# Streaming conformer layer: gated depthwise-convolution block followed by windowed attention block

A Trainium2 kernel in Tile, and a series of changes to it. Each change is traced through the code, then its result is given.

The kernel takes the prompt in blocks of `TA` = 512 rows, two blocks to a pair, with a short sample processed beside block `SAMP_AT`. For each pair a Python loop walks the 48 slots of `order(p)`; a slot projects one group of 128 columns on the tensor engine into a PSUM tile of tag "mm" and finishes it with a sigmoid, a gating step or a Silu. The 31-tap convolution of each column group is queued in two parts: scalar-engine products that GpSimd adds into `pacc`, and taps on the vector engine, both emitted by `pump` against a credit per slot. `sched` hangs the loads, norms and transposes of the next blocks on slot numbers. Data dependences order the engines, and the slots of the tags `big` (6), `quad` (8), "mm" (3) and "tr" (2) bound what can be live at once.

## The inputs

The reference program's inputs, by name, type and shape:

~~~text
x_prompt: float32 [1, 4096, 1024]
x_sample: float32 [1, 64, 1024]
state_conv: float32 [1, 1, 30, 1024]
cache_k: float32 [1, 128, 2, 64]
cache_v: float32 [1, 128, 2, 64]
a_pre_g: float32 [1, 1024]
a_w_in: float32 [1, 1024, 3072]
a_b_in: float32 [1, 3072]
a_w_dw: float32 [1, 31, 1024]
a_b_dw: float32 [1, 1024]
a_ln_g: float32 [1, 1024]
a_ln_b: float32 [1, 1024]
a_w_out: float32 [1, 1024, 1024]
a_b_out: float32 [1, 1024]
a_post_g: float32 [1, 1024]
kv_g: float32 [1024]
w_kv: float32 [1024, 256]
b_pre_g: float32 [1, 1024]
b_w_in: float32 [1, 1024, 2048]
b_sinks: float32 [1, 16]
b_w_out: float32 [1, 1024, 1024]
b_post_g: float32 [1, 1024]
~~~

## The kernel

This version passes the check below. Parts that the changes do not touch are left out, as marked.

~~~python
from collections import deque
from contextlib import ExitStack
import numpy as np
import concourse.bass as bass
import concourse.tile as tile
from concourse import mybir
from concourse.masks import make_identity
from concourse._compat import with_exitstack
F16 = mybir.dt.float16
F32 = mybir.dt.float32
AF = mybir.ActivationFunctionType
ALU = mybir.AluOpType
PSUM = bass.MemoryType.PSUM
DRAM = bass.MemoryType.DRAM
P = 128
D = 1024
KB = D // P
G4 = P // 4
GF = D // 4
W31 = 31
HALO = W31 - 1
CH = 64
NH = 16
HD = 64
WIN = 128
EPS = 1e-6
SX = 16.0
SW = 64.0
SP = SX * SW
SQ = 4.0
SN = 512.0
TA = 512
TB = 256
KH = KB // 2
HN = 512
NSLOT = 13
POOL_TAPS = 11
SPLIT_FIRST = ("ps_gl_0_0", "ps_a_0_0", "ps_gl_1_0", "ps_a_1_0")
END_F = 0.7
SAMP_AT = 2
TC = 2 * TA
HALVES = 2
EARLY = 10
Y_SB = 10
LA_LAST = {36: -6, 39: -5, 43: -4}
LA_TAIL = ((), (-3,), (), (-2,), (), (-1,), (), ())
OA_TAIL = (1, 1, 1, 1, 1, 1, 1, 1)
LA_ORDER = (
# ... lines 49 to 51 left out
EARLY_D = 5.0
TAIL_D = 0.5
TAIL_P = 5.2
EARLY_P = 10.0
PER = 9.7
SHARE = (0.2, 0.1, 0.2, 0.1, 0.2, 0.2)
G_AT = 2
R_DW, R_DWB, R_LG, R_LB, R_BIN, R_HIST = 0, 31, 32, 33, 34, 37
NROW = R_HIST + HALO
# ... lines 61 to 66 left out
):
    nc = tc.nc
    x_p = ins["x_prompt"][0]
    x_s = ins["x_sample"][0]
    y_p, y_s, cv_p, cv_s, ck_p, cvv_p, ck_s, cvv_s = outs
    y_p, y_s = y_p[0], y_s[0]
    SEQ = x_p.shape[0]
    NS = x_s.shape[0]
    NT = SEQ + NS
    cpool = ctx.enter_context(tc.tile_pool(name="const", bufs=1))
    wpool = ctx.enter_context(tc.tile_pool(name="weights", bufs=1))
    dpool = ctx.enter_context(tc.tile_pool(name="scratch", bufs=1, space=DRAM))
    pst = ctx.enter_context(tc.tile_pool(name="ps", bufs=2, space=PSUM))
    def ps_mm(shape, name):
        return pst.tile(shape, F32, tag="mm", name=name, bufs=3)
    pcv, pacc = {}, {}
    def ps_cv(shape, name):
        return pcv["pool"].tile(shape, F32, tag="cv", name=name)
    def ps_s2(shape, name):
        return pst.tile(shape, F32, tag="s2", name=name, bufs=1)
    def blocks(sizes):
        out = []
        t = 0
        for n in sizes:
            out.append((t, n, x_p, y_p, t, False))
            t += n
        assert t == SEQ
        return out, (SEQ, NS, x_s, y_s, 0, True)
    ident = cpool.tile([P, P], F32, name="ident")
    make_identity(nc, ident)
    neghalf = cpool.tile([P, 1], F32, name="neghalf")
    nc.gpsimd.memset(neghalf, -0.5)
    gsc = cpool.tile([P, 3, KB], F32, name="gsc")
    fold = cpool.tile([P, P], F32, name="fold")
    c_scr = dpool.tile([KB, P, NT], F32, name="c_scr")
    g_scr = dpool.tile([KB, P, NT], F32, name="g_scr")
    u_scr = dpool.tile([KB, P, HALO + CH], F32, name="u_scr")
    x1_scr = dpool.tile([NT, D], F32, name="x1_scr")
    def slot(shape, dt, name):
        return wpool.tile(shape, dt, tag="w", name=name, bufs=NSLOT)
    class Weight:
        def __init__(self, name):
            self.t = [[slot([P, 2, KH, HN], F16, f"{name}_{k}{n}") for n in range(2)] for k in range(2)]
        def at(self, z, kb, c0, cn):
            return self.t[kb // KH][c0 // HN][:, z, kb % KH, c0 % HN : c0 % HN + cn]
    class Narrow:
        def __init__(self, name):
            self.t = slot([P, 2, KB, 2 * P], F16, name)
        def at(self, z, kb, c0, cn):
            return self.t[:, z, kb, c0 : c0 + cn]
    w_a = Weight("w_a")
    w_gl = Weight("w_gl")
    w_gt = Weight("w_gt")
    def split_weight(dst, src, st, kbs, c0, cn, dc0, gain, pool_hi=False, now=True, quads=False):
        if quads:
            src_v = src.rearrange("(g kb c) n -> g c kb n", g=4, c=G4)
# ... lines 123 to 144 left out
    def rstd_of(pool, ssq, np_, mul, add, name):
        r = pool.tile([P, 1], F32, tag="rr", name=name, bufs=6)
# ... lines 147 to 150 left out
        return r
    def mm3(out, wts, mov, low_last=False):
        n = len(wts)
        if low_last:
# ... lines 155 to 174 left out
    def transpose_x(xh, n, hi, lo, half, name):
        ps = pst.tile([P, 4, P], F32, tag="tr", name=f"pst_{name}_{half}")
# ... lines 177 to 182 left out
    wk = ctx.enter_context(tc.tile_pool(name="wk", bufs=1))
    tn = ctx.enter_context(tc.tile_pool(name="tiny", bufs=1))
    sm = main_w.enter_context(tc.tile_pool(name="sm", bufs=2))
    ones = sm.tile([P, P], F32, tag="ones", name="ones", bufs=1)
    nc.gpsimd.memset(ones, 1.0 / D)
    pt = sm.tile([P, KB, NROW], F32, tag="pt", name="pt", bufs=1)
    wdw = pt[:, :, R_DW : R_DW + W31]
    def big(shape, dt, name):
        return wk.tile(shape, dt, tag="big", name=name, bufs=6)
    def quad(shape, dt, name):
        return wk.tile(shape, dt, tag="quad", name=name, bufs=8)
    ltiles = [(i * P, P, x_p, i * P) for i in range(SEQ // P)]
    ltiles.append((SEQ, NS, x_s, 0))
    def column_sum(src, n, name):
        s4 = sm.tile([P, 4, P], F32, tag="s4", name=f"s4_{name}", bufs=2)
# ... lines 198 to 201 left out
    L = [dict(t=t) for t in ltiles]
    def ln_load(ti):
        t0, n, _, _ = L[ti]["t"]
        L[ti]["c"] = c = quad([P, KB, P], F32, f"c_{ti}")
        nc.sync.dma_start(out=c[:, :, :n], in_=c_scr[:, :, t0 : t0 + n].rearrange("k p t -> p k t"))
    def ln_loadg(ti):
        t0, n, _, _ = L[ti]["t"]
        L[ti]["g"] = g = (big if ti < 2 else quad)([P, KB, P], F32, f"g_{ti}")
        nc.sync.dma_start(out=g[:, :, :n], in_=g_scr[:, :, t0 : t0 + n].rearrange("k p t -> p k t"))
    def ln_sum1(ti):
        n = L[ti]["t"][1]
        L[ti]["s1"] = column_sum(L[ti]["c"], n, f"mu_{ti}")
    def ln_mean(ti):
        n = L[ti]["t"][1]
        L[ti]["mu"] = mu = pst.tile([P, 512], F32, tag="tr", name=f"mu_{ti}")
        nc.tensor.matmul(mu[:, :n], ones, L[ti]["s1"], start=True, stop=True)
# ... lines 218 to 231 left out
    def ln_var(ti):
# ... lines 233 to 235 left out
        r = sm.tile([P, 1], F32, tag="lnr", name=f"lnr_{ti}")
        nc.vector.tensor_scalar(r[:n], var[:n], scalar1=EPS, scalar2=None, op0=ALU.add)
        nc.gpsimd.tensor_tensor(out=r[:n], in0=r[:n], in1=neghalf[:n], op=ALU.pow)
        L[ti]["dg"] = dg = sm.tile([P, P], F32, tag="dg", name=f"dg_{ti}")
# ... lines 240 to 242 left out
    def ln_bcast(ti):
        n = L[ti]["t"][1]
        L[ti]["rb"] = rb = ps_s2([P, 512], f"rb_{ti}")
        nc.tensor.matmul(rb[:, :n], ones[:n, :], L[ti]["dg"][:n, :n], start=True, stop=True)
# ... lines 247 to 272 left out
        def go(name, k):
            if name in fns and 0 <= k < len(L):
                fns[name](k)
# ... lines 276 to 283 left out
    def pl_tile(tag, name):
        if rowv["early"] is None:
            return rowv["pool"].tile([P, D], F32, tag=tag, name=name)
# ... lines 287 to 296 left out
        def run(ti):
            t0, n, xsrc, s0 = L[ti]["t"]
            hl = L[ti]["hl"]
            if h == 0:
                L[ti]["x"] = x = pl_tile("x", f"xr_{ti}")
                nc.sync.dma_start(out=x[:n], in_=xsrc[s0 : s0 + n, :])
            wts = [(hl[:, 0, kb, :n], hl[:, 1, kb, :n]) for kb in range(KB)]
            def mov(g):
                return [(w_oa.at(0, kb, g * HN, HN), w_oa.at(1, kb, g * HN, HN)) for kb in range(KB)]
            if n < P:
                if h == 0:
                    p0, p1 = ps_mm([P, 512], f"psy_{ti}_0"), ps_cv([P, 512], f"psy_{ti}_1")
                    mm3_pair(p0[:n], p1[n : 2 * n], wts, mov(0), mov(1))
                    L[ti]["ps"] = p0[:n], p1[n : 2 * n]
                    L[ti]["dst"] = p0[:n], p1[:n]
                return
            ps = (ps_cv if h and pcv else ps_mm)([P, 512], f"psy_{ti}_{h}")
            mm3(ps, wts, mov(h), True)
            L[ti]["ps"] = L[ti]["dst"] = L[ti].get("ps", ()) + (ps,)
        return run
    def y_add(ti):
        n = L[ti]["t"][1]
        dst = L[ti]["dst"]
        ssq = tn.tile([P, 2], F32, tag="ssqy", name=f"sy_{ti}", bufs=4)
# ... lines 321 to 329 left out
        for h in range(2):
            hs = slice(h * 512, h * 512 + 512)
            nc.vector.tensor_tensor(out=dst[h], in0=dst[h], in1=rowv["pga"][:n, hs], op=ALU.mult)
    def y_out(ti):
        t0, n, _, _ = L[ti]["t"]
        x = L[ti]["x"]
        for h in range(2):
            hs = slice(h * 512, h * 512 + 512)
            nc.vector.scalar_tensor_tensor(
                out=x[:n, hs], in0=L[ti]["dst"][h], scalar=L[ti]["r"][:n, 0:1], in1=x[:n, hs],
                op0=ALU.mult, op1=ALU.add,
            )
        nc.sync.dma_start(out=x1_scr[t0 : t0 + n, :], in_=x[:n])
    def y_add_sb(ti):
# ... lines 344 to 349 left out
        ssq = tn.tile([P, 1], F32, tag="ssqy", name=f"sy_{ti}", bufs=4)
# ... lines 351 to 354 left out
    def y_out_sb(ti):
        t0, n, _, _ = L[ti]["t"]
        y, x = L[ti]["y"], L[ti]["x"]
        nc.vector.scalar_tensor_tensor(
            out=y[:n], in0=y[:n], scalar=L[ti]["r"][:n, 0:1], in1=rowv["pga"][:n], op0=ALU.mult, op1=ALU.mult
        )
        nc.gpsimd.tensor_tensor(out=x[:n], in0=x[:n], in1=y[:n], op=ALU.add)
        nc.sync.dma_start(out=x1_scr[t0 : t0 + n, :], in_=x[:n])
    la_fns.update(
        half0=out_half(0), half1=out_half(1),
        yadd=lambda ti: (y_add_sb if ti < Y_SB else y_add)(ti),
        yout=lambda ti: (y_out_sb if ti < Y_SB else y_out)(ti),
    )
    with ExitStack() as ph:
        pa = ph.enter_context(tc.tile_pool(name="pa", bufs=2, reuse_waits="tile"))
        pac = pacc["pool"] = ph.enter_context(tc.tile_pool(name="pac", bufs=1, space=PSUM))
        ba = pa.tile([P, KB], F32, tag="ba", name="ba", bufs=1)
        halo_p = pa.tile([P, KB, HALO], F32, tag="halo_p", name="halo_p", bufs=1)
        halo_s = pt[:, :, R_HIST : R_HIST + HALO]
        sizes = [TA] * (SEQ // TA)
        bl, sb = blocks(sizes)
        bl.append(sb)
        SB = len(bl) - 1
        def in_jobs(b):
            t0, T, xsrc, _, s0, samp = bl[b]
            hT = []
            def alloc():
                if samp:
                    hs = sm.tile([P, 4 * 4, NS], F16, tag="s4", name="hT_s", bufs=2)
                    hT.extend(hs[:, 4 * q : 4 * q + 4, :] for q in range(4))
                else:
                    hT.extend((big if b % 3 == 1 else quad)([P, 4, TA], F16, f"hT_{b}_{q}") for q in range(4))
            def mk(i):
                n = min(P, T - i * P)
                box = {}
                tk = slice(i * P, i * P + n)
                def load():
                    if b == 1:
                        tag = ("pacc", "pacc", "cout", "prod")[i]
                        box["x"] = pa.tile([P, TC], F32, tag=tag, name=f"x_{b}_{i}", bufs=1 + (i < 2))
                    else:
                        box["x"] = big([P, D], F32, f"x_{b}_{i}")
                    nc.sync.dma_start(out=box["x"][:n], in_=xsrc[s0 + i * P : s0 + i * P + n, :])
                def norm():
                    ssq = tn.tile([P, 1], F32, tag="ssqx", name=f"ssq_{b}_{i}", bufs=4)
                    junk = pa.tile([P, D], F16, tag="sig", name=f"junk_{b}_{i}")
                    nc.scalar.activation(junk[:n], box["x"][:n], AF.Square, scale=1.0 / SX, accum_out=ssq[:n])
                    box["r"] = rstd_of(tn, ssq[:n], n, 1.0 / D, EPS / (SX * SX), f"r_{b}_{i}")
                def scale():
                    x = box["x"][:n]
                    if b == 0:
                        nc.vector.tensor_scalar_mul(x, x, box["r"][:n, 0:1])
                    else:
                        nc.scalar.activation(x, x, AF.Copy, scale=box["r"][:n, 0:1])
                def tr(half):
                    def run():
                        if not hT:
                            alloc()
                        transpose_x(box["x"], n, hT[half][:, :, tk], hT[2 + half][:, :, tk], half, f"a{b}_{i}")
                    return run
                return load, norm, (scale, tr(0), tr(1))
            loads, norms, trs = zip(*(mk(i) for i in range((T + P - 1) // P)))
            return hT, loads, norms, trs
        hT, loads, norms, trs = in_jobs(0)
        apg = big([1, D], F32, "apg")
        nc.sync.dma_start(out=apg, in_=ins["a_pre_g"])
        loads[0]()
        ps = pst.tile([P, 4, P], F32, tag="tr", name="pst_apg")
# ... lines 423 to 426 left out
        def load_params():
            rows = quad([NROW, D], F32, "rows")
            def row(r, n, src):
                nc.sync.dma_start(out=rows[r : r + n, :], in_=src)
            row(R_BIN, 3, ins["a_b_in"][0].rearrange("(r n) -> r n", r=3))
            row(R_DW, W31, ins["a_w_dw"][0])
            row(R_DWB, 1, ins["a_b_dw"])
            row(R_LG, 1, ins["a_ln_g"])
            row(R_LB, 1, ins["a_ln_b"])
            row(R_HIST, HALO, ins["state_conv"][0, 0])
            for half in range(2):
                ps = pst.tile([P, 4, P], F32, tag="tr", name=f"pst_rows_{half}")
                for k in range(4):
                    kb = half * 4 + k
                    nc.tensor.transpose(
                        ps[:, k, :NROW], rows[:NROW, kb * P : (kb + 1) * P], ident[:NROW, :NROW]
                    )
                nc.vector.tensor_copy(pt[:, half * 4 : half * 4 + 4, :], ps[:, :, :NROW])
            nc.vector.tensor_scalar_mul(ba, pt[:, :, R_BIN], SP)
            nc.vector.tensor_scalar_mul(wdw, wdw, 1.0 / SP)
            nc.vector.tensor_scalar_mul(halo_s, halo_s, SP)
        def load_gains():
            rows = big([G4, 4 * G4], F32, "gains")
            gr = rows[:, 0 : 2 * G4]
            nc.sync.dma_start(out=gr[:, :G4], in_=ins["kv_g"].rearrange("(q c) -> q c", c=G4))
            nc.sync.dma_start(out=gr[:, G4:], in_=ins["b_pre_g"][0].rearrange("(q c) -> q c", c=G4))
            gt = rows[:, 2 * G4 : 4 * G4]
            nc.vector.transpose(gt, gr)
            gt = gt.rearrange("c (i g b) -> c i g b", i=2, g=4)
            for g in range(4):
                nc.vector.tensor_scalar_mul(gsc[g * G4 : g * G4 + G4, 1:3, :], gt[:, :, g, :], SW)
        a_w = ins["a_w_in"][0]
        def load_wa(dst, base, c0, cn):
            step = 1024 // cn
            for k0 in range(0, KB, step):
                st = big([P, step, cn], F32, "wst")
                split_weight(dst, a_w, st, list(range(k0, k0 + step)), base + c0, cn, c0, 0, True)
        def fetch_wa(dst, base, c0, cn):
            st = quad([P, KB, cn], F32, "wst")
            return split_weight(dst, a_w, st, list(range(KB)), base + c0, cn, c0, 0, True, False)
        def proj(hT, w, col, T, name):
            ps = ps_mm([P, TA], name)
            o = ps[:, :T]
            wts = [(w.at(0, kb, col, P), w.at(1, kb, col, P)) for kb in range(KB)]
            step = P * 2 if name in SPLIT_FIRST else T
            for c0 in range(0, T, step):
                cs = slice(c0, c0 + step)
                mov = [(hT[kb // 4][:, kb % 4, cs], hT[2 + kb // 4][:, kb % 4, cs]) for kb in range(KB)]
                mm3(ps[:, cs], wts, mov)
            return o
        def state_out(dst, halos):
            st = big([HALO, D], F32, "st_out")
            for half in range(2):
                ps = pst.tile([P, 4, P], F32, tag="tr", name=f"pst_st_{half}")
                for k in range(4):
                    nc.tensor.transpose(ps[:HALO, k, :], halos[:, half * 4 + k, :], ident)
                nc.scalar.activation(
                    st[:, half * 512 : half * 512 + 512],
                    ps[:HALO].rearrange("p a b -> p (a b)"),
                    AF.Copy,
                    scale=1.0 / SP,
                )
            nc.sync.dma_start(out=dst, in_=st)
        dq, pq = deque(), deque()
        credit = {"d": 0.0, "p": 0.0}
        clock = {"slot": 0, "pacc": 0, "u": 0, "prod": 0}
        prods = slot([P, 2, TC], F32, "prods")
        LAG = 2
        def conv_jobs(b, j, u, o, T, last):
            t0 = bl[2 * b][0] + o
            cd = (T + 124) / 960.0
            cp = (2.5 * T + 190) / 1200.0
            box = {}
            def prod(k):
                def run():
                    if k == 0:
                        while clock["pacc"] >= 2:
                            force()
                        clock["pacc"] += 1
                        box["pacc"] = pa.tile([P, TC], F32, tag="pacc", name=f"pacc_{b}_{j}")
                    if k == 0:
                        dst = box["pacc"]
                    else:
                        clock["prod"] += 1
                        z = clock["prod"] % 3
                        dst = prods[:, z] if z < 2 else pa.tile([P, TC], F32, tag="prod", name=f"pr_{b}_{j}_{k}", bufs=1)
                    nc.scalar.activation(
                        dst[:, :T],
                        u[:, o + k : o + k + T],
                        AF.Identity,
                        scale=wdw[:, j, k : k + 1],
                        bias=pt[:, j, R_DWB : R_DWB + 1] if k == 0 else 0.0,
                    )
                    pacc = box["pacc"]
                    if k > 0:
                        nc.gpsimd.tensor_tensor(out=pacc[:, :T], in0=pacc[:, :T], in1=dst[:, :T], op=ALU.add)
                    if k == POOL_TAPS - 1:
                        box["ready"] = clock["slot"] + LAG
                return run
            def seed():
                box["acc"] = pac.tile([P, TC], F32, tag="acc", name=f"acc_{b}_{j}")
                k = POOL_TAPS
                nc.scalar.activation(
                    box["acc"][:, :T], u[:, o + k : o + k + T], AF.Identity, scale=wdw[:, j, k : k + 1], bias=0.0
                )
            def tap(k):
                def run():
                    acc = box["acc"]
                    nc.vector.scalar_tensor_tensor(
                        out=acc[:, :T], in0=u[:, o + k : o + k + T], scalar=wdw[:, j, k : k + 1], in1=acc[:, :T],
                        op0=ALU.mult, op1=ALU.add,
                    )
                return run
            def join():
                clock["pacc"] -= 1
                clock["u"] -= last
                out = pa.tile([P, TC], F32, tag="cout", name=f"c_{b}_{j}", bufs=1)
                nc.vector.tensor_tensor(out=out[:, :T], in0=box["acc"][:, :T], in1=box["pacc"][:, :T], op=ALU.add)
                nc.sync.dma_start(out=c_scr[j, :, t0 : t0 + T], in_=out[:, :T])
            for k in range(POOL_TAPS):
                pq.append((cp if k else 0.0, prod(k), None))
            dq.append((0.0, seed, None))
            for k in range(POOL_TAPS + 1, W31):
                dq.append((cd, tap(k), None))
            dq.append((cd, join, box))
        def conv_s_steps(half):
            box = {}
            ks = slice(4 * half, 4 * half + 4)
            def load():
                us = box["us"] = sm.tile([P, 4, HALO + CH], F32, tag="s4", name=f"us_{half}", bufs=2)
                nc.sync.dma_start(out=us, in_=u_scr[ks].rearrange("k p t -> p k t"))
                box["acc"] = ps_s2([P, 4, CH], f"acc_s{half}")
            def tap(k):
                def run():
                    pr = sm.tile([P, 4, CH], F32, tag="s4", name=f"prs_{half}_{k}", bufs=2)
                    nc.gpsimd.tensor_tensor(
                        out=pr, in0=box["us"][:, :, k : k + CH],
                        in1=wdw[:, ks, k : k + 1].to_broadcast([P, 4, CH]), op=ALU.mult,
                    )
                    acc = box["acc"]
                    last = k == W31 - 1
                    dst = pr if last else acc
                    src = acc if k else pt[:, ks, R_DWB : R_DWB + 1].to_broadcast([P, 4, CH])
                    nc.vector.tensor_tensor(out=dst, in0=src, in1=pr, op=ALU.add)
                    if last:
                        nc.sync.dma_start(out=c_scr[ks, :, SEQ : SEQ + CH].rearrange("k p t -> p k t"), in_=dst)
                return run
            return [load] + [tap(k) for k in range(W31)]
        def pump(q, key, amount):
            credit[key] += amount
            while q and credit[key] > 0:
                cost, run, box = q[0]
                if box is not None and box.get("ready", 1 << 30) > clock["slot"]:
                    break
                q.popleft()
# ... lines 582 to 584 left out
        def force():
            cost, run, box = dq[0]
            if box is not None and box.get("ready") is None:
                pq.popleft()[1]()
            else:
                dq.popleft()
                run()
        def gate_slot(b, hT, j):
            t0, T = bl[b][:2]
            ps = proj(hT, w_gt, j * P, T, f"ps_gt_{b}_{j}")
            sg = pa.tile([P, TA], F32, tag="sig", name=f"sg_{b}_{j}")
            nc.scalar.activation(
                sg[:, :T], ps, AF.Silu, scale=1.0 / SP, bias=pt[:, j, R_BIN + 2 : R_BIN + 3]
            )
            nc.sync.dma_start(out=g_scr[j, :, t0 : t0 + T], in_=sg[:, :T])
        hT1, loads1, norms1, trs1 = in_jobs(1)
        def prep(norm, steps):
            norm()
            for fn in steps:
                fn()
        loads[1]()
        gl0 = fetch_wa(w_gl, D, 0, 128)
        loads[2]()
        a0 = fetch_wa(w_a, 0, 0, 128)
        prep(norms[0], trs[0])
        gl0()
# ... lines 611 to 615 left out
        gl1 = fetch_wa(w_gl, D, 128, 128)
        load_params()
        a1 = fetch_wa(w_a, 0, 128, 128)
        gl1()
        a1()
        for i in range(4):
            loads1[i]()
        for i in range(4):
            prep(norms1[i], trs1[i])
        wjobs = {}
        for g in range(4):
            wjobs.setdefault(6 * g + 1, []).append(lambda g=g: load_wa(w_gt, 2 * D, 256 * g, 256))
            if g < 3:
                wjobs.setdefault(12 * g + 7, []).append(lambda g=g: load_wa(w_gl, D, 256 * (g + 1), 256))
                wjobs.setdefault(12 * g + 8, []).append(lambda g=g: load_wa(w_a, 0, 256 * (g + 1), 256))
        def order(p):
            out = []
            if not p:
                out = [(k, 0, j) for j in range(2) for k in ("gl", "a")] + [("gt", 0, j) for j in range(2)]
                out += [(k, 1, j) for j in range(2) for k in ("gl", "a")] + [("gt", 0, j) for j in range(2, 4)]
            for j in range(0 if p else 2, KB - 2):
                A, B = [("gl", 0, j), ("a", 0, j)], [("gl", 1, j), ("a", 1, j)]
                h = j // 4
                gts = [("gt", h, 2 * (j % 4) + z) for z in range(2)]
                out += A + gts + B if p and not h else A + B + gts
            out += [(k, 0, j) for j in range(KB - 2, KB) for k in ("gl", "a")] + [("gt", 1, j) for j in range(4, 6)]
            out += [(k, 1, j) for j in range(KB - 2, KB) for k in ("gl", "a")] + [("gt", 1, j) for j in range(6, 8)]
            return out
        SLOT = 24 * 0.2158
        tail = []
        sjobs = deque()
        def glu_slot(b, hT, j):
            t0, T, _, _, _, samp = bl[b]
            halo = halo_s if samp else halo_p
            ps = proj(hT, w_a, j * P, T, f"ps_a_{b}_{j}")
            o = HALO
            if samp:
                u = tn.tile([P, HALO + CH], F32, tag="us", name=f"us_{j}")
            elif b % 2 == 0:
                while clock["u"] >= 4:
                    force()
                clock["u"] += 1
                u = ubox[j] = pa.tile([P, HALO + TC], F32, tag="u", name=f"u_{b}_{j}", bufs=4)
            else:
                u = ubox[j]
                o += TA
            if o == HALO:
                nc.scalar.copy(u[:, :HALO], halo[:, j, :])
            nc.vector.scalar_tensor_tensor(
# ... lines 665 to 668 left out
                op0=ALU.add,
                op1=ALU.mult,
            )
            if samp:
                nc.scalar.copy(halo[:, j, :], u[:, CH:])
                nc.sync.dma_start(out=u_scr[j], in_=u)
            elif b % 2:
                nc.scalar.copy(halo[:, j, :], u[:, TC:])
                if b == 1 and j < HALVES:
                    conv_jobs(0, j, u, TA, TA, True)
                else:
                    conv_jobs(b // 2, j, u, 0, TC, True)
            elif b == 0 and j < HALVES:
                conv_jobs(0, j, u, 0, TA, False)
        def sig_slot(b, hT, j):
            T = bl[b][1]
            ps = proj(hT, w_gl, j * P, T, f"ps_gl_{b}_{j}")
            sig = sigs[b] = pa.tile([P, TA], F32, tag="sig", name=f"sig_{b}_{j}")
            nc.scalar.activation(
                sig[:, :T], ps, AF.Sigmoid, scale=1.0 / SP, bias=pt[:, j, R_BIN + 1 : R_BIN + 2]
            )
        sigs, ubox = {}, {}
        NP = SB // 2
        sets = {0: hT, 1: hT1}
        late_prep = []
        for p in range(NP):
            sched = {}
            if late_prep:
                for z, fn in zip((0, 0, 1, 1), late_prep):
                    sched.setdefault(z, []).append(fn)
                late_prep = []
            if p + 1 < NP:
                a_, b_ = in_jobs(2 * p + 2), in_jobs(2 * p + 3)
                sets[2 * p + 2], sets[2 * p + 3] = a_[0], b_[0]
                for i in range(4):
                    for z, fn in zip((10, 13, 15, 16, 16), (a_[1][i], a_[2][i]) + a_[3][i]):
                        sched.setdefault(z + 6 * i, []).append(fn)
                for i, z in enumerate((33, 35, 43, 45)):
                    sched.setdefault(z, []).append(b_[1][i])
                for i, z in enumerate((36, 37, 45, 46)):
                    sched.setdefault(z, []).append(b_[2][i])
                for i, z in enumerate((40, 41, 46, 47)):
                    for fn in b_[3][i][:1]:
                        sched.setdefault(z, []).append(fn)
                for i, z in enumerate((42, 43)):
                    for fn in b_[3][i][1:]:
                        sched.setdefault(z, []).append(fn)
                late_prep = [*b_[3][2][1:], *b_[3][3][1:]]
            if p == 0:
                hTs, l, nm, tr = in_jobs(SB)
                for z, fn in zip((29, 30, 32, 32, 32), (l[0], nm[0]) + tr[0]):
                    sched.setdefault(z, []).append(fn)
            if p == 1:
                load_gains()
            if p == SAMP_AT // 2 + 1:
                sched.setdefault(3, []).append(lambda: state_out(cv_s[0, 0], halo_s))
            for m, (kind, half, j) in enumerate(order(p)):
                b = 2 * p + half
                both = b == SAMP_AT
                if p == 0:
                    for fn in wjobs.get(m, []):
                        fn()
                late = kind == "gt" and b == SB - 1
                if late:
                    tail.append((b, sets[b], j))
                elif kind == "gl":
                    sig_slot(b, sets[b], j)
                elif kind == "a":
                    glu_slot(b, sets[b], j)
                    if both:
                        sig_slot(SB, hTs, j)
                        glu_slot(SB, hTs, j)
                else:
                    gate_slot(b, sets[b], j)
                    if both:
                        gate_slot(SB, hTs, j)
                for fn in sched.get(m, []):
                    fn()
                if p + 1 == NP and m in LA_LAST:
                    la_iter(LA_LAST[m], la_fns)
                if not late:
                    clock["slot"] += 1
                    pump(pq, "p", SLOT)
                    pump(dq, "d", SLOT - (0.8 if kind == "a" else 0.2))
                if sjobs and not late:
                    sjobs.popleft()()
            if p == SAMP_AT // 2:
                sjobs.extend(conv_s_steps(0) + conv_s_steps(1))
        state_out(cv_p[0, 0], halo_p)
        while sjobs:
            sjobs.popleft()()
        w_oa = Weight("w_oa")
        oaj = deque((c0, k0) for c0 in (0, 512) for k0 in range(0, KB, 2))
        def w_oa_job():
            c0, k0 = oaj.popleft()
            st = big([P, 2, 512], F32, "wst")
            split_weight(w_oa, ins["a_w_out"][0], st, [k0, k0 + 1], c0, 512, c0, None)
        ec = [slot([P, 2, D], F32, f"early_{z}") for z in range(4)]
        load_rows(ec[0][:, 0, :], ec[0][:, 1, :])
        rowv["early"] = ec
        for q_, args in enumerate(tail):
            for ti in LA_TAIL[q_] if q_ < len(LA_TAIL) else ():
                la_iter(ti, la_fns)
# ... lines 772 to 774 left out
            gate_slot(*args)
            clock["slot"] += 1
            pump(pq, "p", TAIL_P)
            pump(dq, "d", TAIL_D)
        while oaj:
            w_oa_job()
        for ti in range(EARLY):
            la_iter(ti, la_fns)
            clock["slot"] += 2
            pump(pq, "p", EARLY_P)
            pump(dq, "d", EARLY_D)
        pump(pq, "p", 1e9)
        clock["slot"] += LAG
        pump(dq, "d", 1e9)
    pcv["pool"] = ctx.enter_context(tc.tile_pool(name="pcv", bufs=2, space=PSUM))
    bb, sb = blocks([TB] * (SEQ // TB))
    bb.append(sb)
    nb = len(bb)
    h_scr = dpool.tile([nb, 4, P, KB * TB], F16, name="h_scr")
    q_scr = dpool.tile([nb, 2, 2, P, 2, 4, P], F16, name="q_scr")
    k_scr = dpool.tile([2, P, SEQ], F16, name="k_scr")
    v_scr = dpool.tile([SEQ, 2, P], F16, name="v_scr")
    wg_scr = dpool.tile([2, P, 2, KH, HN], F16, name="wg_scr")
    wob_scr = dpool.tile([4, P, 2, KH, HN], F16, name="wob_scr")
    k_scs = dpool.tile([2, P, WIN + CH], F16, name="k_scs")
    v_scs = dpool.tile([WIN + CH, 2, P], F16, name="v_scs")
# ... lines 801 to 807 left out
    gq = cpool.tile([P, 4, KB], F32, name="gq")
    for j in range(4):
        nc.gpsimd.tensor_scalar(gq[:, j], gsc[:, 2], scalar1=2.0**j, scalar2=None, op0=ALU.mult)
    OPS = ("A11", "S1", "S2", "A12", "S3", "A22", "S4")
# ... lines 812 to 817 left out
    def strassen_chunk(pool, dst, names, base, i, hc):
        HC = HN // 2
        box = {}
        def load():
            box["st"] = st = pool.tile([P, 2, 2, HC], F32, tag="st", name="wst", bufs=1)
            src = ins["b_w_in"][0].rearrange("(g h kb c) n -> g c h kb n", g=4, h=2, c=G4)
            for g in range(4):
                for h in range(2):
                    s2 = src[g, :, h, i, base : base + D].rearrange("c (m n) -> c m n", m=2)
                    nc.sync.dma_start(
                        out=st[g * G4 : g * G4 + G4, h], in_=s2[:, :, hc * HC : hc * HC + HC]
                    )
        def comp():
# ... lines 831 to 841 left out
            def comb(name, a, b, op):
                v[name] = pool.tile([P, HC], F32, tag="sw", name=f"sw_{name}", bufs=2)
                nc.gpsimd.tensor_tensor(out=v[name], in0=v[a], in1=v[b], op=op)
            def put(name):
                if name in names:
                    o = dst[name][:, :, i, hc * HC : hc * HC + HC]
                else:
                    o = pool.tile([P, 2, HC], F16, tag="wo", name=f"wo_{name}", bufs=1)
# ... lines 850 to 864 left out
        return load, comp
    def sprod(ps, w, rhs, first, last):
        for j in range(KH):
            for kb in range(KH):
# ... lines 869 to 875 left out
    def strassen(w, h, t, tmp, out, nm):
        def bl(kh, th):
            return lambda z, kb: h[z][:, KH * kh + kb, th * P : th * P + P]
        def tl(x):
            return lambda z, kb: t[z][:, x, kb, :]
        X = {}
        def cp(name, src):
            X[name] = tmp(f"{name}_{nm}", name)
            nc.scalar.copy(X[name], src)
        def p1():
            X["X"] = ps_mm([P, KH, P], f"sx_{nm}")
            sprod(X["X"], w["A11"], bl(0, 0), True, False)
            cp("P1", X["X"])
        def p5():
            X["Z"] = ps_cz([P, KH, P], f"sz_{nm}")
            sprod(X["Z"], w["S1"], tl(0), True, False)
        def p6():
            sprod(X["X"], w["S2"], tl(1), False, False)
            cp("U2", X["X"])
# ... lines 895 to 902 left out
        def p4():
            sprod(X["X"], w["A22"], tl(3), False, True)
            out(1, 0, X["X"], None)
        def p3():
            sprod(X["Z"], w["S4"], bl(1, 1), False, True)
            out(0, 1, X["Z"], X["U2"])
# ... lines 909 to 921 left out
    def prep_x1(b, xs):
# ... lines 923 to 926 left out
        for i in range((T + P - 1) // P):
            n = min(P, T - i * P)
            box = xs[i]
            def norm(i=i, n=n, box=box):
                x, nj = box["x"], n // G4
                ssq = tn.tile([P, 4], F32, tag="ssqx4", name=f"ssqx_{b}_{i}")
                for j in range(nj):
                    nc.scalar.activation(
                        hT[1][:, 2 * j : 2 * j + 2, i * P : i * P + P], x[:, j].rearrange("p (k t) -> p k t", k=2),
                        AF.Square, scale=1.0 / SX, accum_out=ssq[:, j : j + 1],
                    )
                tot = pst.tile([P, 4, P], F32, tag="tr", name=f"tot_{b}_{i}")
                nc.tensor.matmul(tot[:, 0, :nj], fold, ssq[:, :nj], start=True, stop=True)
                r = box["r"] = tn.tile([P, 4], F32, tag="rr4", name=f"rx_{b}_{i}")
                nc.vector.tensor_scalar(
                    r[:, :nj], tot[:, 0, :nj], scalar1=EPS / (SX * SX), scalar2=None, op0=ALU.add
                )
                nc.gpsimd.tensor_tensor(
                    out=r[:, :nj], in0=r[:, :nj], in1=neghalf.to_broadcast([P, nj]), op=ALU.pow
                )
            def tr(half, i=i, n=n, box=box):
# ... lines 948 to 950 left out
                ps = pst.tile([P, 2, GF], F32, tag="tr", name=f"pst_b{b}_{i}_{half}")
# ... lines 952 to 963 left out
        def xv(i, kh):
            x = xs[i]["x"].rearrange("p j f -> p (j f)").rearrange("p (h k t) -> p h k t", h=2, k=KB)
            return x[:, :, KH * kh : KH * kh + KH, :]
# ... lines 967 to 972 left out
            def run():
                if samp:
                    if part == 0:
                        x = xs[0]["x"].rearrange("p j f -> p (j f)")[:, : KB * CH].rearrange("p (k t) -> p k t", k=KB)
                        d = big([P, KH, CH], F32, "dx_s")
                        nc.gpsimd.tensor_tensor(out=d, in0=x[:, KH:], in1=x[:, :KH], op=ALU.subtract)
                        nc.scalar.copy(tT[0][:, 0, :, :CH], d)
                        nc.vector.tensor_tensor(out=tT[0][:, 1, :, :CH], in0=d, in1=tT[0][:, 0, :, :CH], op=ALU.subtract)
                    return
                sub = ALU.subtract
                if part == 0:
                    tf = xs[0]["tf"] = big([P, 2, 2, KH, CH], F32, f"tf_{b}_0")
                    nc.gpsimd.tensor_tensor(out=tf[:, 0], in0=xv(1, 1), in1=xv(1, 0), op=sub)
                    nc.gpsimd.tensor_tensor(out=tf[:, 1], in0=tf[:, 0], in1=xv(0, 0), op=ALU.add)
                    split_t(2, tf[:, 0])
                    split_t(1, tf[:, 1])
                else:
                    t2 = xs[0]["tf"]
                    tf = big([P, 2, 2, KH, CH], F32, f"tf_{b}_1")
                    nc.gpsimd.tensor_tensor(out=tf[:, 0], in0=xv(1, 0), in1=xv(0, 0), op=sub)
                    nc.gpsimd.tensor_tensor(out=tf[:, 1], in0=xv(0, 1), in1=t2[:, 1], op=sub)
                    split_t(0, tf[:, 0])
                    split_t(3, tf[:, 1])
# ... lines 996 to 1028 left out
    def proj_qkv(b, ht, pool):
# ... lines 1030 to 1032 left out
        def put_k(src, n, scale, dst, name):
            o = pool.tile([P, 2, TB], F16, tag="ko", name=name, bufs=1)
# ... lines 1035 to 1039 left out
        def put_v(src, n, scale, dst, name):
            o = pool.tile([P, 2, P], F16, tag="vo", name=name)
# ... lines 1042 to 1046 left out
        def k_job():
            if samp:
                ck = big([P, D], F32, "cache_k")
                nc.sync.dma_start(out=ck[:, :P], in_=ins["cache_k"][0].rearrange("t k d -> t (k d)"))
                psk = pst.tile([P, 4, P], F32, tag="tr", name="ps_ck")
# ... lines 1052 to 1077 left out
        def put_q(kv, th, src):
            n = min(P, T)
            if kv not in zq:
                zq[kv] = [pool.tile([P, 2, 4, P], F16, tag="qo", name=f"q{z}_{b}_{kv}", bufs=4) for z in range(2)]
# ... lines 1082 to 1109 left out
    with ExitStack() as ph:
        pl = ph.enter_context(tc.tile_pool(name="pl", bufs=2, reuse_waits="tile"))
        load_rows(
            pl.tile([P, D], F32, tag="bo", name="bo", bufs=1), pl.tile([P, D], F32, tag="pga", name="pga", bufs=1)
# ... lines 1114 to 1118 left out
        def kv_chunk(k0):
            box = {}
            def load():
                st = pl.tile([P, 4, 2 * P], F32, tag="st", name="wst", bufs=1)
                box["f"] = split_weight(
                    w_kv, ins["w_kv"], st, list(range(k0, k0 + 4)), 0, 256, 0, 1, now=False, quads=True
                )
# ... lines 1126 to 1150 left out
    stp = ctx.enter_context(tc.tile_pool(name="stp", bufs=1))
    CT = {}
    HT = {}
# ... lines 1154 to 1198 left out
    def tmp(name, tag):
        return stp.tile([P, KH, P], F32, tag=tag, name=name)
    bias = stp.tile([P, 3 * CH], F32, tag="bias", name="bias", bufs=1)
    nc.sync.dma_start(out=bias, in_=ins["alibi"])
    sk = stp.tile([P, 2, 4], F32, tag="sk", name="sk", bufs=1)
# ... lines 1204 to 1206 left out
    nsk = stp.tile([P, 2, 4], F32, tag="nsk", name="nsk", bufs=1)
    unsc = stp.tile([P, 2, 4], F32, tag="unsc", name="unsc", bufs=1)
# ... lines 1209 to 1212 left out
    def load_v(key, src, n):
        v = vt[key] = stp.tile([P, 3, 2, P], F16, tag="v", name=f"v_{key}", bufs=4)
# ... lines 1215 to 1220 left out
    def load_att(b):
# ... lines 1222 to 1228 left out
        for kv in range(2):
            raw = stp.tile([P, 2, 2, 4, P], F16, tag="qraw", name=f"qraw_{b}_{kv}", bufs=1)
# ... lines 1231 to 1244 left out
        ks = stp.tile([P, 2, 2, P + TB], F16, tag="ks", name=f"ks_{b}", bufs=2)
# ... lines 1246 to 1261 left out
    with ExitStack() as ph:
        p3 = ph.enter_context(tc.tile_pool(name="p3", bufs=2, reuse_waits="tile"))
# ... lines 1264 to 1267 left out
        def put_w_ob(g, k):
            box = {}
            def load():
                box["st"] = st = p3.tile([P, HN], F32, tag="wos", name=f"wob_{g}_{k}", bufs=1)
                nc.sync.dma_start(out=st, in_=wob_v[:, k, g * HN : g * HN + HN])
            def comp():
                w = p3.tile([P, 2, HN], F16, tag="wow", name=f"wobs_{g}_{k}", bufs=1)
# ... lines 1275 to 1318 left out
    with ExitStack() as ph:
        pb = ph.enter_context(tc.tile_pool(name="pb", bufs=2, reuse_waits="tile"))
        U, OG = {}, {}
        pgb = pb.tile([P, D], F32, tag="pgb", name="pgb", bufs=1)
        nc.sync.dma_start(out=pgb, in_=ins["b_post_g"][0].partition_broadcast(P))
        nc.vector.tensor_scalar_mul(pgb, pgb, 1.0 / SP)
        def att_scores(b, i, kv):
# ... lines 1326 to 1332 left out
            pbuf = pb.tile([P, 4, 6 * CH], F32, tag="p", name=f"p_{nm}")
            mx = pb.tile([P, 2, 4], F32, tag="mx", name=f"mx_{nm}")
# ... lines 1335 to 1361 left out
            def stats():
                st = u["st"] = pb.tile([P, 5, 2, 4], F32, tag="st", name=f"st_{nm}")
                a = slice(0, npar)
                def bc(x):
                    return x[:, kv : kv + 1, :].to_broadcast([P, npar, 4])
# ... lines 1367 to 1383 left out
        def att_probs(b, i, kv):
# ... lines 1385 to 1405 left out
            for kind, c0, w, _ in kinds:
                ps = pst.tile([P, 4, P], F32, tag="tr", name=f"ptr_{nm}_{kind}")
                for t in range(4):
                    nc.tensor.transpose(ps[:w, t, :], pbuf[:, t, c0 : c0 + w], ident)
                pT = pb.tile([P, 2, 4, P], F16, tag="pT", name=f"pT_{nm}_{kind}", bufs=3)
# ... lines 1411 to 1458 left out
        def y_jobs(b, i):
# ... lines 1460 to 1462 left out
            def half(h):
                ogT = OG[b, i]
                if h == 0:
                    box["x"] = x = big([P, D], F32, f"x1r_{b}_{i}")
                    nc.sync.dma_start(out=x[:n], in_=x1_scr[t0 + i * P : t0 + i * P + n, :])
                    box["ssq"] = tn.tile([P, 2], F32, tag="ssqy", name=f"ssqy_{b}_{i}", bufs=4)
                wts = [(ogT[:, 0, k, :n], ogT[:, 1, k, :n]) for k in range(KB)]
                def mv(g):
                    return [(w_ob.at(0, k, g * HN, HN), w_ob.at(1, k, g * HN, HN)) for k in range(KB)]
# ... lines 1472 to 1513 left out
        def force(key):
            while any(k == key for _, k, _ in fill):
                _, _, fn = fill.popleft()
                fn()
# ... lines 1518 to 1564 left out
_INS = [
# ... lines 1566 to 1569 left out
def kernel(**inputs):
# ... lines 1571 to 1582 left out
    for name in _INS:
        a = np.ascontiguousarray(inputs[name])
        arrays[f"in_{name}"] = a
        args[name] = nc.dram_tensor(f"in_{name}", a.shape, _mybir.dt.from_np(a.dtype), kind="ExternalInput").ap()
# ... lines 1587 to 1589 left out
    args["alibi"] = nc.dram_tensor("alibi", arrays["alibi"].shape, F32, kind="ExternalInput").ap()
    outs = [
        nc.dram_tensor(f"out_{i}", s, F32, kind="ExternalOutput").ap() for i, s in enumerate(shapes)
# ... lines 1593 to 1598 left out
~~~

## The check

Each version is built for the chip and then run in the instruction-level simulator with its race detector on. The run must end, and the outputs must be finite and agree with the reference within bounds. A version can fail by a data race (a PSUM bank conflict among them), a semaphore race, a deadlock, NaN or inf, wrong values, a read of memory that it has not written, or a refusal by the build. The simulator fills memory that was never written with NaN and refuses most reads of bytes that still belong to an earlier tile. Tile gives a tile its slot at its first write; tiles of one tag take their slots in the order in which the code first writes them, while other ready work may be reordered; a deadlock over slots is found when the kernel is built.

## Change 1, to the kernel above

~~~diff
--- before.py
+++ after.py
@@ -39,7 +39,6 @@
 END_F = 0.7
 SAMP_AT = 2
 TC = 2 * TA
-HALVES = 2
 EARLY = 10
 Y_SB = 10
 LA_LAST = {36: -6, 39: -5, 43: -4}
@@ -492,8 +491,8 @@
         clock = {"slot": 0, "pacc": 0, "u": 0, "prod": 0}
         prods = slot([P, 2, TC], F32, "prods")
         LAG = 2
-        def conv_jobs(b, j, u, o, T, last):
-            t0 = bl[2 * b][0] + o
+        def conv_jobs(b, j, u, T):
+            t0 = bl[2 * b][0]
             cd = (T + 124) / 960.0
             cp = (2.5 * T + 190) / 1200.0
             box = {}
@@ -512,7 +511,7 @@
                         dst = prods[:, z] if z < 2 else pa.tile([P, TC], F32, tag="prod", name=f"pr_{b}_{j}_{k}", bufs=1)
                     nc.scalar.activation(
                         dst[:, :T],
-                        u[:, o + k : o + k + T],
+                        u[:, k : k + T],
                         AF.Identity,
                         scale=wdw[:, j, k : k + 1],
                         bias=pt[:, j, R_DWB : R_DWB + 1] if k == 0 else 0.0,
@@ -527,19 +526,19 @@
                 box["acc"] = pac.tile([P, TC], F32, tag="acc", name=f"acc_{b}_{j}")
                 k = POOL_TAPS
                 nc.scalar.activation(
-                    box["acc"][:, :T], u[:, o + k : o + k + T], AF.Identity, scale=wdw[:, j, k : k + 1], bias=0.0
+                    box["acc"][:, :T], u[:, k : k + T], AF.Identity, scale=wdw[:, j, k : k + 1], bias=0.0
                 )
             def tap(k):
                 def run():
                     acc = box["acc"]
                     nc.vector.scalar_tensor_tensor(
-                        out=acc[:, :T], in0=u[:, o + k : o + k + T], scalar=wdw[:, j, k : k + 1], in1=acc[:, :T],
+                        out=acc[:, :T], in0=u[:, k : k + T], scalar=wdw[:, j, k : k + 1], in1=acc[:, :T],
                         op0=ALU.mult, op1=ALU.add,
                     )
                 return run
             def join():
                 clock["pacc"] -= 1
-                clock["u"] -= last
+                clock["u"] -= 1
                 out = pa.tile([P, TC], F32, tag="cout", name=f"c_{b}_{j}", bufs=1)
                 nc.vector.tensor_tensor(out=out[:, :T], in0=box["acc"][:, :T], in1=box["pacc"][:, :T], op=ALU.add)
                 nc.sync.dma_start(out=c_scr[j, :, t0 : t0 + T], in_=out[:, :T])
@@ -584,7 +583,7 @@
             credit[key] = min(credit[key], 3.0)
         def force():
             cost, run, box = dq[0]
-            if box is not None and box.get("ready") is None:
+            if box.get("ready") is None:
                 pq.popleft()[1]()
             else:
                 dq.popleft()
@@ -633,13 +632,11 @@
             if not p:
                 out = [(k, 0, j) for j in range(2) for k in ("gl", "a")] + [("gt", 0, j) for j in range(2)]
                 out += [(k, 1, j) for j in range(2) for k in ("gl", "a")] + [("gt", 0, j) for j in range(2, 4)]
-            for j in range(0 if p else 2, KB - 2):
+            for j in range(0 if p else 2, KB):
                 A, B = [("gl", 0, j), ("a", 0, j)], [("gl", 1, j), ("a", 1, j)]
                 h = j // 4
                 gts = [("gt", h, 2 * (j % 4) + z) for z in range(2)]
                 out += A + gts + B if p and not h else A + B + gts
-            out += [(k, 0, j) for j in range(KB - 2, KB) for k in ("gl", "a")] + [("gt", 1, j) for j in range(4, 6)]
-            out += [(k, 1, j) for j in range(KB - 2, KB) for k in ("gl", "a")] + [("gt", 1, j) for j in range(6, 8)]
             return out
         SLOT = 24 * 0.2158
         tail = []
@@ -674,12 +671,7 @@
                 nc.sync.dma_start(out=u_scr[j], in_=u)
             elif b % 2:
                 nc.scalar.copy(halo[:, j, :], u[:, TC:])
-                if b == 1 and j < HALVES:
-                    conv_jobs(0, j, u, TA, TA, True)
-                else:
-                    conv_jobs(b // 2, j, u, 0, TC, True)
-            elif b == 0 and j < HALVES:
-                conv_jobs(0, j, u, 0, TA, False)
+                conv_jobs(b // 2, j, u, TC)
         def sig_slot(b, hT, j):
             T = bl[b][1]
             ps = proj(hT, w_gl, j * P, T, f"ps_gl_{b}_{j}")
@@ -694,7 +686,7 @@
         for p in range(NP):
             sched = {}
             if late_prep:
-                for z, fn in zip((0, 0, 1, 1), late_prep):
+                for z, fn in zip((0, 0, 0, 1, 1, 1), late_prep):
                     sched.setdefault(z, []).append(fn)
                 late_prep = []
             if p + 1 < NP:
@@ -703,25 +695,21 @@
                 for i in range(4):
                     for z, fn in zip((10, 13, 15, 16, 16), (a_[1][i], a_[2][i]) + a_[3][i]):
                         sched.setdefault(z + 6 * i, []).append(fn)
-                for i, z in enumerate((33, 35, 43, 45)):
+                for z, i in ((39, 0), (41, 1)):
                     sched.setdefault(z, []).append(b_[1][i])
-                for i, z in enumerate((36, 37, 45, 46)):
-                    sched.setdefault(z, []).append(b_[2][i])
-                for i, z in enumerate((40, 41, 46, 47)):
-                    for fn in b_[3][i][:1]:
-                        sched.setdefault(z, []).append(fn)
-                for i, z in enumerate((42, 43)):
-                    for fn in b_[3][i][1:]:
-                        sched.setdefault(z, []).append(fn)
-                late_prep = [*b_[3][2][1:], *b_[3][3][1:]]
+                for i in range(2):
+                    for fn in (b_[2][i],) + b_[3][i]:
+                        sched.setdefault(44 + i, []).append(fn)
+                    sched.setdefault(45 + i, []).append(b_[1][2 + i])
+                for fn in (b_[2][2],) + b_[3][2]:
+                    sched.setdefault(47, []).append(fn)
+                late_prep = [b_[2][3], *b_[3][3]]
             if p == 0:
                 hTs, l, nm, tr = in_jobs(SB)
-                for z, fn in zip((29, 30, 32, 32, 32), (l[0], nm[0]) + tr[0]):
+                for z, fn in zip((36, 37, 38, 38, 38), (l[0], nm[0]) + tr[0]):
                     sched.setdefault(z, []).append(fn)
             if p == 1:
                 load_gains()
-            if p == SAMP_AT // 2 + 1:
-                sched.setdefault(3, []).append(lambda: state_out(cv_s[0, 0], halo_s))
             for m, (kind, half, j) in enumerate(order(p)):
                 b = 2 * p + half
                 both = b == SAMP_AT
@@ -753,6 +741,7 @@
                 if sjobs and not late:
                     sjobs.popleft()()
             if p == SAMP_AT // 2:
+                state_out(cv_s[0, 0], halo_s)
                 sjobs.extend(conv_s_steps(0) + conv_s_steps(1))
         state_out(cv_p[0, 0], halo_p)
         while sjobs:
~~~

The change drops the half-length convolution jobs of the first block pair, puts the last two column groups in the same slot order as those before them, reschedules the next blocks' and the sample's preparation, and calls `state_out` for `cv_s` right after the sample's pair. Two things are to be checked: whether each `big` tile, `st_out` included, gets a slot without waiting on later "tr" tiles, and whether `force` always meets a `dq` head whose `box` is a dict.

`big` has `bufs=6`, and in pair 0 `hT_1` holds four through slot 47. The sample's `x` loads at slot 36 and is transposed at 38; `x_3_0` and `x_3_1` load at 39 and 41 and are transposed at 44 and 45, ahead of the loads at 45 and 46 that reuse their slots. At the end of pair 1 `hT_4` holds four and `x_5_3` one. The "tr" tiles of `x_5_2`, from slot 47, precede `pst_st_0`, so `st_out` takes the slot that `x_5_2` leaves.

`force` runs only at `clock["u"] >= 4` or, in `prod(0)`, at `clock["pacc"] >= 2`. Eight jobs cost 191 in `dq` against 229 credited per pair, except in the last pair, whose `late` slots skip `pump`. There jobs 3, 4 and 5 join at slots 30, 36 and 43, before `prod(0)` of jobs 5, 6 and 7 at 33, 39 and in the tail. `pacc` stands at 1 on each of these entries and `u` peaks at 3, so `force` never meets a head without a dict.

Verdict: it passes the check.

Result: the version passed the check.

## Change 2, on top of change 1

~~~diff
--- before.py
+++ after.py
@@ -78,7 +78,7 @@
     pst = ctx.enter_context(tc.tile_pool(name="ps", bufs=2, space=PSUM))
     def ps_mm(shape, name):
         return pst.tile(shape, F32, tag="mm", name=name, bufs=3)
-    pcv, pacc = {}, {}
+    pcv = {}
     def ps_cv(shape, name):
         return pcv["pool"].tile(shape, F32, tag="cv", name=name)
     def ps_s2(shape, name):
@@ -366,7 +366,7 @@
     )
     with ExitStack() as ph:
         pa = ph.enter_context(tc.tile_pool(name="pa", bufs=2, reuse_waits="tile"))
-        pac = pacc["pool"] = ph.enter_context(tc.tile_pool(name="pac", bufs=1, space=PSUM))
+        pac = ph.enter_context(tc.tile_pool(name="pac", bufs=1, space=PSUM))
         ba = pa.tile([P, KB], F32, tag="ba", name="ba", bufs=1)
         halo_p = pa.tile([P, KB, HALO], F32, tag="halo_p", name="halo_p", bufs=1)
         halo_s = pt[:, :, R_HIST : R_HIST + HALO]
@@ -388,11 +388,7 @@
                 box = {}
                 tk = slice(i * P, i * P + n)
                 def load():
-                    if b == 1:
-                        tag = ("pacc", "pacc", "cout", "prod")[i]
-                        box["x"] = pa.tile([P, TC], F32, tag=tag, name=f"x_{b}_{i}", bufs=1 + (i < 2))
-                    else:
-                        box["x"] = big([P, D], F32, f"x_{b}_{i}")
+                    box["x"] = big([P, D], F32, f"x_{b}_{i}")
                     nc.sync.dma_start(out=box["x"][:n], in_=xsrc[s0 + i * P : s0 + i * P + n, :])
                 def norm():
                     ssq = tn.tile([P, 1], F32, tag="ssqx", name=f"ssq_{b}_{i}", bufs=4)
@@ -612,16 +608,13 @@
         prep(norms[2], trs[2])
         a0()
         prep(norms[3], trs[3])
-        gl1 = fetch_wa(w_gl, D, 128, 128)
         load_params()
-        a1 = fetch_wa(w_a, 0, 128, 128)
-        gl1()
-        a1()
         for i in range(4):
             loads1[i]()
-        for i in range(4):
             prep(norms1[i], trs1[i])
-        wjobs = {}
+        gl1 = fetch_wa(w_gl, D, 128, 128)
+        a1 = fetch_wa(w_a, 0, 128, 128)
+        wjobs = {3: [gl1], 4: [a1]}
         for g in range(4):
             wjobs.setdefault(6 * g + 1, []).append(lambda g=g: load_wa(w_gt, 2 * D, 256 * g, 256))
             if g < 3:
@@ -629,10 +622,7 @@
                 wjobs.setdefault(12 * g + 8, []).append(lambda g=g: load_wa(w_a, 0, 256 * (g + 1), 256))
         def order(p):
             out = []
-            if not p:
-                out = [(k, 0, j) for j in range(2) for k in ("gl", "a")] + [("gt", 0, j) for j in range(2)]
-                out += [(k, 1, j) for j in range(2) for k in ("gl", "a")] + [("gt", 0, j) for j in range(2, 4)]
-            for j in range(0 if p else 2, KB):
+            for j in range(KB):
                 A, B = [("gl", 0, j), ("a", 0, j)], [("gl", 1, j), ("a", 1, j)]
                 h = j // 4
                 gts = [("gt", h, 2 * (j % 4) + z) for z in range(2)]
~~~

The change loads block 1's `x` tiles into `big`, interleaves those loads with their preparation, defers the `gl1` and `a1` splits to slots 3 and 4, and drops the first pair's own opening order. Two things are to be checked: whether columns 128 to 255 of `w_gl` and `w_a` are written before `proj` reads them, and whether the `x_1` tiles and `hT_1` fit the six `big` slots in first-write order.

Pair 0 now has `gl` and `a` of `j` = 0 at slots 0 to 3, two `gt` at 4 and 5, then `gl` of `j` = 1 at slots 6 and 8 and `a` at 7 and 9. The entries of `wjobs` run ahead of their slot's projection, so `gl1` is emitted before slot 3 and `a1` before slot 4. Columns 128 to 255 are first read at slot 6 in `w_gl` and at slot 7 in `w_a`, after both splits. Their two `quad` staging tiles and `hT_0` make six of eight, and `hT_2` is first written only at slot 16.

`prep(norms[3], trs[3])` stands before the first load of block 1, so every `x_0` tile is transposed by earlier code. Then `x_1_0` is written; its `tr(0)` writes `hT` halves 0 and 2 and `tr(1)` halves 1 and 3. With `x_1_1` that makes six. `x_1_2` takes the slot of `x_1_0` and `x_1_3` that of `x_1_1`, each freed by transposes emitted before the load, so no tile waits on later code.

Verdict: it passes the check.

Result: the version passed the check.

## Change 3, to the kernel above

~~~diff
--- before.py
+++ after.py
@@ -753,6 +753,7 @@
                 if sjobs and not late:
                     sjobs.popleft()()
             if p == SAMP_AT // 2:
+                state_out(cv_s[0, 0], halo_s)
                 sjobs.extend(conv_s_steps(0) + conv_s_steps(1))
         state_out(cv_p[0, 0], halo_p)
         while sjobs:
~~~

The change adds a `state_out(cv_s[0, 0], halo_s)` call at the end of the sample's pair and keeps the scheduled call in the next pair. Two things are to be checked: whether `st_out` can take a `big` slot there without waiting on the transposes held in `late_prep`, and whether the two writes of `cv_s` are ordered and carry the same finished `halo_s`.

`state_out` takes one `big` tile, `st_out`, and two "tr" tiles, `pst_st_0` and `pst_st_1`; `big` has six slots and "tr" two. At the end of pair 1 `hT_4` holds four `big` slots, and `x_5_2` and `x_5_3`, loaded at slots 43 and 45, hold two. Their transposes are in `late_prep`, emitted at slots 0 and 1 of pair 2. The `pst_st_` tiles need only `halo_s` and `ident`, so they take both "tr" slots, and only the activations into `st_out` read them. `st_out` waits for a `big` slot; `x_5_2` frees one only after it gets a "tr" slot. `hT_4` is read until slot 39 of pair 2, but slot 4 needs all 512 columns of `hT_5`, and later "mm" tiles queue behind it. The circle is closed.

`halo_s` gets its last copy at `("a", 0, 7)`, slot 39 of pair 1, before either call, so both writes of `cv_s` would carry the same rows. The build stops before their order matters.

Verdict: it deadlocks.

Result: the version deadlocked.

~~~text
DeadlockException: Deadlock detected!
Tile early_0_8928 (needed by I-8932, InstDMACopy from kernel.py::291) is waiting for a slot of tag 'w' of pool 'weights' (bufs=13); all of that tag's slots are held by prods_126, w_a_00_79, w_a_01_80, w_a_10_81, w_a_11_82, w_gl_00_83, w_gl_01_84, w_gl_10_85, w_gl_11_86, w_gt_00_87, w_gt_01_88, w_gt_10_89, w_gt_11_90.
Tile st_out_5260 (needed by I-5266, InstActivation from kernel.py::483) is waiting for a slot of tag 'big' of pool 'wk' (bufs=6); all of that tag's slots are held by hT_4_0_3656, hT_4_1_3657, hT_4_2_3658, hT_4_3_3659, x_5_2_5062, x_5_3_5161.
Tile pst_a5_2_0_5301 (needed by I-5302, InstMatmult from kernel.py::179) is waiting for a slot of tag 'tr' of pool 'ps' (bufs=2); all of that tag's slots are held by pst_st_0_5261, pst_st_1_5267.
[cut]
~~~

## Change 4, to the kernel above

~~~diff
--- before.py
+++ after.py
@@ -716,7 +716,7 @@
                 late_prep = [*b_[3][2][1:], *b_[3][3][1:]]
             if p == 0:
                 hTs, l, nm, tr = in_jobs(SB)
-                for z, fn in zip((29, 30, 32, 32, 32), (l[0], nm[0]) + tr[0]):
+                for z, fn in zip((36, 37, 38, 38, 38), (l[0], nm[0]) + tr[0]):
                     sched.setdefault(z, []).append(fn)
             if p == 1:
                 load_gains()
~~~

The change moves the sample's load, norm, scale and transposes in the first pair from slots 29 to 32 to slots 36 to 38. Two things are to be checked: whether the sample's `x` tile gets a `big` slot without needing block 3's later transposes, given `hT_1`, `x_3_0` and `x_3_1`, and whether `hT_s` is complete before `sig_slot` and `glu_slot` read it.

In first-write order `big` receives `x_3_0` at slot 33, `x_3_1` at 35 and the sample's `x` at 36. `hT_1` holds four of the six slots, so the sample's `x` finds none. `x_3_0` and `x_3_1` are transposed at 42 and 43, the sample at 38. "tr" tiles are first written in code order, so block 3's follow the sample's, which need the sample's `x`. `hT_1` gives no way out. At slot 37 `norm` writes `junk`, tag "sig", from that `x`. `ps_gl_0_7` and `ps_gt_1_4`, from slots 38 and 40, are read only by activations that write later "sig" tiles, and the gating step of `ps_a_0_7`, from slot 39, needs the sigmoid of `ps_gl_0_7`. These three hold the three "mm" slots. The projections of slots 41 to 47, the last readers of `hT_1`, get none. All six slots wait on work behind the waiting load.

`hT_s` would be filled at slot 38 of pair 0 and is read from slot 1 of pair 1, which is the right order. Its source is never loaded, so the build ends in a deadlock.

Verdict: it deadlocks.

Result: the version deadlocked.

~~~text
DeadlockException: Deadlock detected!
Tile us_1_3157 (needed by I-3158, InstTensorCopy from kernel.py::663) is waiting for a slot of tag 'us' of pool 'tiny' (bufs=1); all of that tag's slots are held by us_0_2810.
Tile early_0_8914 (needed by I-8918, InstDMACopy from kernel.py::291) is waiting for a slot of tag 'w' of pool 'weights' (bufs=13); all of that tag's slots are held by prods_126, w_a_00_79, w_a_01_80, w_a_10_81, w_a_11_82, w_gl_00_83, w_gl_01_84, w_gl_10_85, w_gl_11_86, w_gt_00_87, w_gt_01_88, w_gt_10_89, w_gt_11_90.
Tile x_8_0_2215 (needed by I-2216, InstDMACopy from kernel.py::397) is waiting for a slot of tag 'big' of pool 'wk' (bufs=6); all of that tag's slots are held by hT_1_0_330, hT_1_1_331, hT_1_2_332, hT_1_3_333, x_3_0_2068, x_3_1_2169.
[cut]
~~~

## Change 5, to the kernel above

~~~diff
--- before.py
+++ after.py
@@ -716,7 +716,7 @@
                 late_prep = [*b_[3][2][1:], *b_[3][3][1:]]
             if p == 0:
                 hTs, l, nm, tr = in_jobs(SB)
-                for z, fn in zip((29, 30, 32, 32, 32), (l[0], nm[0]) + tr[0]):
+                for z, fn in zip((36, 37, 38, 38, 38), (l[0], nm[0]) + tr[0]):
                     sched.setdefault(z, []).append(fn)
             if p == 1:
                 load_gains()
@@ -753,6 +753,7 @@
                 if sjobs and not late:
                     sjobs.popleft()()
             if p == SAMP_AT // 2:
+                state_out(cv_s[0, 0], halo_s)
                 sjobs.extend(conv_s_steps(0) + conv_s_steps(1))
         state_out(cv_p[0, 0], halo_p)
         while sjobs:
~~~

The change moves the sample's preparation in the first pair to slots 36 to 38 and adds a `state_out` call for `cv_s` at the end of the sample's pair. Two things are to be checked: whether `st_out` gets a `big` slot independently of the transposes in `late_prep`, and whether the sample's `x` tile gets one independently of the transposes of `x_3_0` and `x_3_1`.

`state_out` takes `st_out` from `big` and both "tr" slots for `pst_st_0` and `pst_st_1`, which are read only into `st_out`. At the end of pair 1 `hT_4`, `x_5_2` and `x_5_3` hold all six `big` slots, and the transposes that free the last two sit in `late_prep`, behind `pst_st_1` in "tr". That is a circle, but it lies in pair 1.

Pair 0 comes first. There `hT_1` holds four `big` slots, `x_3_0` (slot 33) and `x_3_1` (slot 35) the other two, and the sample's `x` asks for one at slot 36. Block 3's transposes, at 42 and 43, need "tr" tiles that follow the sample's at 38, and those need the sample's `x`. `hT_1` is read until slot 47. The sample's `junk` at slot 37 goes ahead of the "sig" tiles that would drain `ps_gl_0_7` and `ps_gt_1_4`, and `ps_a_0_7` between them needs the sigmoid of `ps_gl_0_7`; with three "mm" slots no projection after slot 40 starts. No holder can leave, so this deadlock is met before `st_out` matters.

Verdict: it deadlocks.

Result: the version deadlocked.

~~~text
DeadlockException: Deadlock detected!
Tile us_1_3157 (needed by I-3158, InstTensorCopy from kernel.py::663) is waiting for a slot of tag 'us' of pool 'tiny' (bufs=1); all of that tag's slots are held by us_0_2810.
Tile early_0_8928 (needed by I-8932, InstDMACopy from kernel.py::291) is waiting for a slot of tag 'w' of pool 'weights' (bufs=13); all of that tag's slots are held by prods_126, w_a_00_79, w_a_01_80, w_a_10_81, w_a_11_82, w_gl_00_83, w_gl_01_84, w_gl_10_85, w_gl_11_86, w_gt_00_87, w_gt_01_88, w_gt_10_89, w_gt_11_90.
Tile x_8_0_2215 (needed by I-2216, InstDMACopy from kernel.py::397) is waiting for a slot of tag 'big' of pool 'wk' (bufs=6); all of that tag's slots are held by hT_1_0_330, hT_1_1_331, hT_1_2_332, hT_1_3_333, x_3_0_2068, x_3_1_2169.
[cut]
~~~
